# A change to a kernel

A Trainium2 kernel in raw Bass. Each change is traced through the code before it is run; then its result is given, and at the end why.

## The inputs

From the reference program:

~~~python
D_MODEL = 1024
BATCH = 1
SEQ = 256
DEPTH = 1
D_MIX = D_MODEL
MLSTM_WIDTH = D_MIX // 2
MLSTM_HEADS = 4
MLSTM_HEAD_DIM = MLSTM_WIDTH // MLSTM_HEADS
MLSTM_CHUNK = 64
CONV_WIDTH = 4
POOL_WIDTH = D_MIX - MLSTM_WIDTH
POOL_WINDOWS = (2, 4, 8, 16)
POOL_GROUPS = len(POOL_WINDOWS)
POOL_GROUP_DIM = POOL_WIDTH // POOL_GROUPS
N_IN = 4 * MLSTM_WIDTH + 2 * MLSTM_HEADS + POOL_WIDTH
N_EXPERTS = 32
TOP_K = 4
D_FF = D_MODEL
SWIGLU_LIMIT = 7.0
SWIGLU_ALPHA = 1.702
EXPERT_BLOCK = 128
EPS = 1e-5
FOX_HEADS = 8
FOX_HEAD_DIM = 128
FOX_WIDTH = FOX_HEADS * FOX_HEAD_DIM
FOX_BLOCK = 128
GDN_HEADS = 8
GDN_HEAD_K = 128
GDN_HEAD_V = 128
GDN_K_WIDTH = GDN_HEADS * GDN_HEAD_K
GDN_V_WIDTH = GDN_HEADS * GDN_HEAD_V
GDN_CONV = 4
GDN_CONV_CH = 2 * GDN_K_WIDTH + GDN_V_WIDTH
GDN_CHUNK = 64
D_FF_2 = 2816
FFN_CONV = 3
EPS_2 = 1e-6
D_IN = sum(IN_SIZES)
_drawn_inputs = setup_inputs
def setup_inputs(seed=0):
    out = dict(first_inputs(seed))
    for name, value in second_inputs(seed + 1).items():
        if name != "x":
            out[name + "_2"] = value
    return out
def setup_inputs(seed=0):
    import zlib
    import numpy as np
    out = dict(_drawn_inputs(seed))
    spreads = {}
    factors = {'ig_b': 64.0, 'b_gate': 8.0, 'b_up': 8.0, 'b_down': 8.0, 'gdn_norm_2': 3.723}
    for name, (base, spread) in spreads.items():
        noise = np.random.default_rng([zlib.crc32(name.encode()), seed]).standard_normal(out[name].shape)
        drawn = base * np.exp(spread * noise) if base else spread * noise
        out[name] = __import__('jax').numpy.asarray(drawn.astype(out[name].dtype))
    for name, factor in factors.items():
        out[name] = (out[name] * factor).astype(out[name].dtype)
    return out
~~~

## The kernel

This version passes the check below. Parts that the changes do not touch are left out, as marked.

~~~python
from contextlib import ExitStack
import numpy as np
import concourse.bass as bass
from concourse import mybir
F32 = mybir.dt.float32
F32R = mybir.dt.float32r
I32 = mybir.dt.int32
U32 = mybir.dt.uint32
ALU = mybir.AluOpType
ACT = mybir.ActivationFunctionType
AX = mybir.AxisListType
P = 128
D = 1024
S = 256
NT = S // P
KC = D // P
# ... lines 17 to 25 left out
    def __init__(self, sem, tag, buf, first=0, slots=SLOTS):
# ... lines 27 to 68 left out
    def moved(self, eng, key):
        b, n = self.at[key]
        eng.wait_ge(self.free[b], n + 1)
    def done(self, eng, key):
        self.take(eng, key)
class Units:
    BUFS = 4
    def __init__(self, sem, ring, banks, high, low, splits):
        self.sem, self.ring, self.banks, self.high, self.low = sem, ring, banks, high, low
        self.before = {who: len(splits.at[who]) for who in splits.at}
# ... lines 79 to 84 left out
    def raw(self, u):
        g, kind, q, _ = self.units[u]
        p = self.ring.slot(g)
# ... lines 88 to 108 left out
    def ahead(self, eng, who, n):
        for u in range(self.emitted.get(who, 0), min(n + self.BUFS, len(self.units))):
# ... lines 111 to 113 left out
            lo = self.buf(self.low, u).rearrange("p (c n) -> p c n", c=KC)
            if who == "high":
                if u >= self.BUFS:
                    self.used(eng, u - self.BUFS)
                eng.wait_ge(self.ring.loaded[g % self.ring.slots], landed_c(g))
# ... lines 119 to 124 left out
    def ready(self, pe, u):
        pe.wait_ge(self.sem("low%d_split" % (u % 2)), self.before["low%d" % (u % 2)] + u // 2 + 1)
    def freed(self, sp, g):
        for who in (0, 1):
            n = sum(w[0] <= g for w in self.units[who::2])
            sp.wait_ge(self.sem("low%d_split" % who), self.before["low%d" % who] + n)
class Splits:
    BUFS = 3
    BY_ONE = (4, 6, 8, 10, 12)
    def __init__(self, sem, ring, banks, high, low):
        self.sem, self.ring, self.banks, self.high, self.low = sem, ring, banks, high, low
# ... lines 136 to 141 left out
    def raw(self, u):
        g, kind, q, _ = self.units[u]
        p = self.ring.slot(g)
# ... lines 145 to 151 left out
    def lo(self, u):
        return self.part(self.low, u)
# ... lines 154 to 162 left out
    def ahead(self, eng, who, n):
        for u in range(self.emitted.get(who, 0), min(n, len(self.units))):
            self.emitted[who] = u + 1
            if who == "high":
# ... lines 167 to 172 left out
                self.ring.landed(eng, self.units[u][0])
# ... lines 174 to 188 left out
    def __init__(self, eng, sem, n=0):
        self.eng, self.sem, self.n = eng, sem, n
# ... lines 191 to 208 left out
def build(nc, A, out):
    top = ExitStack()
# ... lines 211 to 216 left out
    def sb(name, shape, dt=F32, stack=None):
        return (stack or top).enter_context(nc.sbuf_tensor(name, shape, dt))
    with top:
        ps = top.enter_context(nc.psum_tensor("ps", [P, 8, 512], F32))
        ring01 = sb("ring01", [P, 2, PIECE])
        x = sb("x", [P, NT, D])
        with ExitStack() as first:
            hTl_first = sb("hTl_first", [P, KC, S], F32R, first)
        xn = sb("xn", [P, NT, D])
        hT = sb("hT", [P, KC, S])
        ident = sb("ident", [P, P])
        tri = sb("tri", [P, P])
        ones = sb("ones", [P, 2 * P])
        stat = sb("stat", [P, 17])
        zeros = sb("zeros", [1, P])
        prow1 = sb("prow1", [P, P])
        prow2 = sb("prow2", [P, P])
        prm1 = sb("prm1", [P, P])
        prm2 = sb("prm2", [P, P])
        passes = sb("passes", [1, 2], I32)
        g2 = sb("g2", [P, KC])
        ab = top.enter_context(ExitStack())
        ring25 = sb("ring25", [P, 4, PIECE], stack=ab)
        extra = sb("extra", [P, 2, PIECE], stack=ab)
        with ExitStack() as first:
            sb("spare_first", [P, PIECE], stack=first)
            hTh_first = sb("hTh_first", [P, KC, S], F32R, first)
        spare = sb("spare", [P, 2, PIECE], stack=ab)
        with ExitStack() as first:
            high_first = sb("high_first", [P, Splits.BUFS, D], F32R, first)
            low_first = sb("low_first", [P, Splits.BUFS, D], F32R, first)
        last_spare = sb("last_spare", [P, PIECE], stack=ab)
        btab = sb("btab", [96, D], stack=ab)
        gain = sb("gain", [P, D], stack=ab)
        f8 = sb("f8", [P, NT, 8], stack=ab)
        pick = sb("pick", [P, NT, CAP], stack=ab)
        e4 = sb("e4", [P, NT, TOPK], stack=ab)
        iota_e = sb("iota_e", [P, NE], stack=ab)
        ustrict = sb("ustrict", [P, P], stack=ab)
        slot = sb("slot", [P, NT, NE], stack=ab)
        gate = sb("gate", [P, NT, NE], stack=ab)
        iota_cap = sb("iota_cap", [P, 2, CAP], stack=ab)
        fold = sb("fold", [P, 32], stack=ab)
        ring = Ring(sem, "ringA", (ring01, ring25), first=5)
        pieces = Pieces(sem, ring, extra, spare, last_spare)
        banks = Banks(sem, "bankA", ps)
        k = Kit(nc, sem, ident, ones, stat, x, xn, hT)
        splits = Splits(sem, ring, banks, high_first, low_first)
        with ExitStack() as a:
            phase_a(nc, A, sem, lambda n, s, dt=F32: sb(n, s, dt, a), ring, banks, k, locals())
        ringC = Ring(sem, "ringC", (ring01,), slots=2)
        banksC = Banks(sem, "bankC", ps)
        with ExitStack() as b:
            phase_b(nc, A, sem, lambda n, s, dt=F32: sb(n, s, dt, b), ring, banks, locals())
        ab.close()
        high = sb("high", [P, Units.BUFS, D], F32R)
        low = sb("low", [P, Units.BUFS, D], F32R)
        hTh = sb("hTh", [P, KC, S], F32R)
# ... lines 275 to 291 stand in the diff
    def __init__(self, nc, sem, ident, ones, stat, x, xn, hT):
        self.nc, self.sem, self.ident, self.ones, self.stat = nc, sem, ident, ones, stat
        self.x, self.xn, self.hT = x, xn, hT
    @staticmethod
    def nth(tag):
        return {"n1": 1, "n2": 2, "nm": 4, "nf": 5, "nn": 6, "fin": 8}[tag]
    @staticmethod
    def scaled(tag):
        return {"n1": 0, "n2": 2, "nm": 6, "nn": 8, "fin": 10}[tag]
    @staticmethod
    def squares_by(tag):
        return {"n1": (2,), "n2": (4, 6), "nm": (7, 8, 9), "nn": (12, 13), "fin": (15, 17)}[tag]
    @staticmethod
    def half_squares_by(tag):
        return {"n2": (3, 5), "nn": (10, 11), "fin": (14, 16)}[tag]
    def prepare(self, act):
        act.activation(self.stat[:, 16:17], self.ones[:, 0:1], ACT.Sqrt)
    def squares_of(self, act, t, h, n, junk):
        c = slice(h * D // 2, (h + 1) * D // 2)
        i = 4 * n + 2 * h + t
        act.activation(junk[:, t, c], self.x[:, t, c], ACT.Square, accum_out=self.stat[:, i:i + 1])\
            .then_inc(self.sem("norm_squares"), 1)
    def mean(self, v, chain, tag, c, r, eps):
        v.wait_ge(self.sem("norm_squares"), self.squares_by(tag)[0])
        v.tensor_scalar(c, c, 1.0 / D, eps, ALU.mult, ALU.add).then_inc(self.sem("norm_mean"), 1)
        v.wait_ge(self.sem("norm_root"), self.nth(tag))
    def squares(self, act, tag, n, junk, before=None):
        for t in range(NT):
            if before:
                before(t)
            act.activation(junk[:, t, :], self.x[:, t, :], ACT.Square,
                           accum_out=self.stat[:, 4 * n + t:4 * n + t + 1]).then_inc(self.sem("norm_squares"), 1)
    def root(self, act, tag, n):
        c = self.stat[:, 4 * n:4 * n + 2]
        act.wait_ge(self.sem("norm_mean"), self.nth(tag))
        act.activation(c, c, ACT.Sqrt).then_inc(self.sem("norm_root"), 1)
    def scale(self, v, chain, tag, n, eps, order=None):
        c = self.stat[:, 4 * n:4 * n + 2]
        r = self.stat[:, 4 * n + 2:4 * n + 4]
        self.mean(v, chain, tag, c, r, eps)
        chain(v.reciprocal(r, c))
        for t in range(NT):
            xs, xd = self.x[:, t, :], self.xn[:, t, :]
            if order:
                xs, xd = xs.rearrange("q (k p c) -> q k p c", k=2, c=4), order(xd)
            v.tensor_scalar(xd, xs, r[:, t:t + 1], None, ALU.mult).then_inc(self.sem("norm_scaled"), 1)
    def row_root(self, act, tag, n, t):
        c = self.stat[:, 4 * n + t:4 * n + t + 1]
        r = self.stat[:, 4 * n + 2 + t:4 * n + 3 + t]
        act.wait_ge(self.sem("norm_mean"), self.nth(tag) + t)
        act.wait_ge(self.sem("norm_squares"), self.squares_by(tag)[t])
        act.activation(c, r, ACT.Sqrt, bias=c, scale=1.0 / D).then_inc(self.sem("norm_root"), 1)
    def row_half(self, v, tag, n, t, eps):
        c = self.stat[:, 4 * n + t:4 * n + t + 1]
        v.wait_ge(self.sem("norm_squares"), self.half_squares_by(tag)[t])
# ... lines 347 to 385 left out
    def evacuate(self, v, banks, tag, g, pairs=range(KC // 2)):
# ... lines 387 to 398 left out
class Pieces:
# ... lines 400 to 405 left out
    def __init__(self, sem, ring, extra, spare, last_spare):
        self.loaded = ring.loaded + [sem("extra_loaded%d" % s) for s in range(2)]
        self.spare_loaded = sem("spare_loaded")
        self.before = [ring.nth(EXPERT + s) for s in range(SLOTS)] + [0, 0]
        self.places = [ring.slot(EXPERT + s) for s in range(SLOTS)] + [extra[:, s, :] for s in range(2)]
# ... lines 411 to 423 left out
    def load(self, sp, A, n, e, first=False):
# ... lines 425 to 437 left out
def load_half(sp, A, ring, m, h, e):
    g = EXPERT + 2 * m + h
    w = A[("w_gate", "w_up", "w_down")[m]][0]
    ring.load(sp, g, ring.slot(g).rearrange("p (c n) -> p c n", c=4),
              w[bass.ds(e, 1), h * 512:(h + 1) * 512, :].rearrange("a (c p) n -> p (a c) n", p=P))
def low_parts(k, v, banks, tag, g, high, low):
    for c in range(KC):
        bank = banks.take(v, (tag, c // 2))
        v.wait_ge(k.sem(tag + "_high"), c // 2 * 2 + 2)
        last = v.scalar_tensor_tensor(low[:, c, :], bank[:, c % 2 * S:(c % 2 + 1) * S], g[:, c:c + 1],
# ... lines 448 to 466 left out
def phase_a(nc, A, sem, sb, ring, banks, k, env):
    x, xn, hT, ident, tri, ustrict, ones = (env[n] for n in "x xn hT ident tri ustrict ones".split())
    prow1, prow2, prm1, prm2, slot, iota_cap, passes, f8, e4, iota_e, fold = (
        env[n] for n in "prow1 prow2 prm1 prm2 slot iota_cap passes f8 e4 iota_e fold".split())
# ... lines 471 to 526 left out
    def piece(g):
        return ring.slot(g).rearrange("p (c n) -> p c n", c=KC)
    with nc.Block() as block:
        @block.sync
        def _(sp):
# ... lines 532 to 542 left out
            for j, c0 in enumerate(IN_COLS):
                ring.load(sp, Q_ + j, piece(Q_ + j), w_in[:, c0:c0 + 512].rearrange("(c p) n -> p c n", p=P))
            for n in range(2):
                if n == 1:
                    banks.done(sp, ("qk", 1))
                ring.load(sp, OUT0 + n, piece(OUT0 + n),
# ... lines 549 to 568 left out
        @block.scalar
# ... lines 570 to 642 left out
        @block.gpsimd
# ... lines 644 to 684 left out
        @block.vector
        def _(v):
# ... lines 687 to 704 left out
            v.tensor_reduce(fold[:, :], ident[:, :].rearrange("p (g e) -> p e g", g=4), AX.X, ALU.add)\
# ... lines 706 to 866 left out
            chain(v.reduce_max(cm[:, 0:1], cnt[:, :], AX.X))
# ... lines 868 to 875 left out
        @block.tensor
        def _(pe):
# ... lines 878 to 995 left out
            def pooled_half(n, t):
                ring.landed(pe, OUT0 + n)
# ... lines 998 to 1062 left out
def phase_b(nc, A, sem, sb, ring, banks, env):
    x, xn, ident, ones, prm1, slot, gate, iota_cap, passes, btab, f8, e4, iota_e, fold = (
        env[n] for n in "x xn ident ones prm1 slot gate iota_cap passes btab f8 e4 iota_e fold".split())
# ... lines 1066 to 1107 left out
    with nc.Block() as block:
        @block.sync
        def _(sp):
# ... lines 1111 to 1136 left out
            load_c(sp, A, env["ringC"], 0)
            sp.wait_ge(sem("first_half_used1"), steps)
            load_c(sp, A, env["ringC"], 1)
        @block.vector
# ... lines 1141 to 1226 left out
        @block.scalar
# ... lines 1228 to 1257 left out
        @block.tensor
# ... lines 1259 to 1341 left out
HG = 4
# ... lines 1343 to 1353 left out
def load_c(sp, A, ring, g):
    name, c0 = PIECES_C[g]
    ring.load(sp, g, ring.slot(g).rearrange("p (c n) -> p c n", c=KC),
# ... lines 1357 to 1364 left out
def plan_units(units):
# ... lines 1366 to 1370 left out
    for hg in range(2):
        for w in ("gq", "gk", "gv", "fq", "fk"):
            piece("columns", (None, (w, hg, 0), None, (w, hg, 1)))
        for w in ("fv", "gz"):
# ... lines 1375 to 1388 left out
def first_columns(pe, units, banks, u, key, xh, xl, high_ready, low_ready):
# ... lines 1390 to 1392 left out
    wl = [units.buf(units.low, u + i) for i in range(2)]
# ... lines 1394 to 1412 left out
def columns(pe, units, banks, u, keys, xh, xl, before=None, first=None):
    if first:
        first_columns(pe, units, banks, u, keys[0], xh, xl, *first)
    for q in range(2 if first else 0, 4):
# ... lines 1417 to 1420 left out
        wl = units.buf(units.low, u + q)
# ... lines 1422 to 1425 left out
            w = slice(c * P, (c + 1) * P)
            pe.matmul(out, wh[:, w], xh[:, c, :], start=c == 0, stop=False)
            pe.matmul(out, wh[:, w], xl[:, c, :], start=False, stop=False)
        units.ready(pe, u + q)
        for c in range(KC):
            last = pe.matmul(out, wl[:, c * P:(c + 1) * P], xh[:, c, :], start=False, stop=c == KC - 1)
        units.finish(last, u + q)
def rows(pe, units, banks, u, keys, xh, xl, before=None):
    bank = [banks.claim(pe, key) for key in keys]
    for q in range(4):
        if before:
            before(q)
        wh = units.buf(units.high, u + q).rearrange("p (c n) -> p c n", c=2)
        wl = units.buf(units.low, u + q).rearrange("p (c n) -> p c n", c=2)
        units.high_ready(pe, u + q)
        for t in range(NT):
            a = slice(t * P, (t + 1) * P)
            for c in range(2):
                kc = 2 * q + c
                pe.matmul(bank[t], xh[:, kc, a], wh[:, c, :], start=kc == 0, stop=False)
                pe.matmul(bank[t], xl[:, kc, a], wh[:, c, :], start=False, stop=False)
        units.ready(pe, u + q)
        for t in range(NT):
            a = slice(t * P, (t + 1) * P)
            for c in range(2):
                kc = 2 * q + c
                last = pe.matmul(bank[t], xh[:, kc, a], wl[:, c, :], start=False, stop=kc == KC - 1)
            if q == 3 and t == 0:
                banks.filled(last, keys[0])
        units.finish(last, u + q)
def rows_in_turn(pe, units, banks, u, keys, xh, xl):
    for t in range(NT):
        bank = banks.claim(pe, keys[t])
        a = slice(t * P, (t + 1) * P)
        for kc in range(KC):
            q, c = kc // 2, kc % 2
            if t == c == 0:
                units.ready(pe, u + q)
            wh = units.buf(units.high, u + q)[:, c * 512:(c + 1) * 512]
            wl = units.buf(units.low, u + q)[:, c * 512:(c + 1) * 512]
            pe.matmul(bank, xh[:, kc, a], wh, start=kc == 0, stop=False)
            pe.matmul(bank, xh[:, kc, a], wl, start=False, stop=False)
            last = pe.matmul(bank, xl[:, kc, a], wh, start=False, stop=kc == KC - 1)
            if t and c:
                units.finish(last, u + q)
        if t == 0:
            banks.filled(last, keys[0])
def load_up(sp, A, ring, j):
    w = A["w_up_2"][0].rearrange("(c p) (h n) -> p c h n", p=P, h=2)
    dst = ring.slot(UP0 + j).rearrange("p (c h n) -> p c h n", c=KC, h=2)
    for h in range(2):
        ring.load(sp, UP0 + j, dst[:, :, h, :], w[:, :, h, j * 2 * P:(j + 1) * 2 * P])
def load_down(sp, A, ring, j):
    n = min(4, FF_CHUNKS - 4 * j)
# ... lines 1480 to 1486 stand in the diff
    rb = sb("rb", [8, 3])
    rowp = sb("rowp", [8, 2, S])
    both_rows = sb("both_rows", [LOW_ROW + 8, 3, S], F32R)
    row_high, row_low = both_rows[0:8], both_rows[LOW_ROW:LOW_ROW + 8]
    sel = sb("sel", [LOW_ROW + 8, 8, P], F32R)
    ident_r = sb("ident_r", [P, P], F32R)
    GC, BETA, NEGC = range(3)
    temp = xn[0:8, :, :].rearrange("p t (a s) -> p (t a) s", s=S)
    TA, TB, TC, TD, TE, BEG, KD, TF = range(8)
    cols = sb("cols", [P, 6, 8])
    lm = sb("lm", [P, P])
    same = sb("same", [P, LEVELS - 2, P])
    AT_odd = sb("AT_odd", [P, LEVELS - 2, NT, HG, H])
    gT = sb("gT2", [P, 3, HG, S])
    fqk = hT[:, :, :].rearrange("p (a h) s -> p a h s", a=2)
    X, fv = env["X"], env["fv"]
    gz = sb("gz", [P, NT, 512])
    XT = sb("XT", [P, NT, HG, P])
    work = sb("work", [P, 2, NT, HG * P])
    ATm = work[:, 0]
    prod, oddT = (work[:, 1, i].rearrange("p (h n) -> p h n", h=HG) for i in range(2))
    prod_last = work[:, 0, 0].rearrange("p (t h n) -> p t h n", t=NT, h=HG)
    natural = XT.rearrange("p t h n -> p (t h) n").rearrange("p (h t) n -> p h t n", t=NT)
    inverse = X
    def kept(l, odd):
        half = (X, XT)[(l - 1) % 2].rearrange("p t h n -> p (t h n)")[:, odd * HG * P:(odd + 1) * HG * P]
        return half.rearrange("p (h t n) -> p h t n", h=HG, t=NT)
    def two(i):
        return slice(2 * i, 2 * i + 2)
    def split_again(ap, l):
        return ap.rearrange("p h t n -> p (h t n)").rearrange("p (m o r) -> p m o r", o=2, r=1 << l)
    def next_columns(l, i, odd):
        if l + 1 == LAST:
            flat = natural[:, two(i)].rearrange("p h t n -> p (h t n)")
            return flat.rearrange("p (m o q r) -> p m o q r", m=4, o=2, q=2)[:, :, :, odd, :]
        half = (X, XT)[l % 2].rearrange("p t h n -> p (t h n)").rearrange("p (o q) -> p o q", o=2)
        mine = half[:, :, 2 * P * i:2 * P * (i + 1)].rearrange("p o (m q r) -> p m o q r", q=2, r=1 << l)
        return mine[:, :, :, odd, :]
    AT = xn[:, 0, :].rearrange("p (t h n) -> p t h n", t=NT, h=HG)
    attnT = xn[:, 1, :].rearrange("p (t h n) -> p t h n", t=NT, h=HG)
    def sq(j):
        return (X, XT)[j // 2][:, j % 2].rearrange("p h n -> p (h n)")
    vb = sb("vb", [P, NT, HG, P])
    wg2 = X.rearrange("p t h n -> p (t h) n")
    wg2_high, wg2_low = (yf[0][:, 4 * i:4 * i + 4, :].rearrange("p c (a n) -> p (c a) n", a=2) for i in range(2))
    kbg = sb("kbg", [P, HG, P])
    kdec = sb("kdec", [P, HG, P])
    egb = sb("egb", [P, HG, P])
    tok = egb[:, 0:2, :].rearrange("p a n -> p (a n)")
    u = gT[:, 2].rearrange("p h (t n) -> p t h n", t=NT)
    wTn = sb("wTn", [P, HG, P])
    state = sb("state", [P, HG, P])
    o = gT[:, 1].rearrange("p h (t n) -> p t h n", t=NT)
    osum = sb("osum", [P, NT, HG])
    prob = work[:, :, :, :].rearrange("p a t n -> p (a t n)")[:, 0:HG * 384].rearrange("p (h n) -> p h n", h=HG)
    probT = hT[:, :, :].rearrange("p c s -> p (c s)")[:, 0:HG * 384].rearrange("p (h n) -> p h n", h=HG)
    negmask = sb("negmask", [P, P], F32R)
    fmax = sb("fmax", [P, HG, NT])
    fsum = sb("fsum", [P, HG, NT])
    banks.plan(*[("nm", j) for j in range(4)], "rt", ("rw", 0), ("rw", 1))
    for hg in range(2):
        banks.plan(("gq", hg, 0), ("gq", hg, 1), *([("oT", 0, 0), ("oT", 0, 1)] if hg else []),
                   ("gk", hg, 0), ("gk", hg, 1),
                   ("gv", hg, 0), ("gv", hg, 1), *([] if hg else ["cols"]),
                   ("fq", hg, 0), ("fq", hg, 1), *[("ss", hg, j) for j in range(4)], *[("rb", hg, h) for h in range(HG)],
                   ("fk", hg, 0), ("fk", hg, 1), *[("kq", hg, h) for h in range(HG)],
                   *[(w, hg, t) for w in ("kt", "vt") for t in range(NT)],
                   ("fv", hg, 0), ("fv", hg, 1), *[("x1", hg, t) for t in range(NT)],
                   ("gz", hg, 0), ("gz", hg, 1))
        for l in range(1, LAST):
            banks.plan(*[(w, hg, l, i) for w in ("tr", "t1", "xx") for i in range(2)])
            banks.skip(2)
        banks.plan(*[(w, hg, LAST, i) for w in ("tr", "t1", "xt") for i in range(2)])
        banks.skip(2)
        banks.plan(*[("lo", hg, h) for h in range(HG)], ("u0", hg), ("wT", hg), ("st", hg), ("o0", hg), ("u1", hg),
                   *[("pt", hg, h) for h in range(HG)], ("o1", hg), ("pv", hg, 0), ("pv", hg, 1))
    banks.plan(*[(w, 0, j) for w in ("gf", "gg") for j in range(2)], ("oT", 1, 0), ("oT", 1, 1),
               ("bf", 0, 0), ("bf", 0, 1))
    sgf, sgg = X.rearrange("p t h n -> p t (h n)"), fv
# ... lines 1566 to 1572 stand in the diff
                sp.dma_start(rb[:, i:i + 1], A[name].rearrange("a h -> h a")).then_inc(sem("rb_in"), 16)
            for h, prow in enumerate((prow1, prow2)):
                for i in range(3):
                    sp.dma_start(prow[FF_CHUNKS * i:FF_CHUNKS * (i + 1), :],
                                 A["ffn_conv_w_2"][0, i, h * FF_CHUNKS * P:(h + 1) * FF_CHUNKS * P]
                                 .rearrange("(c p) -> c p", p=P)).then_inc(sem("taps_in"), 16)
            sp.wait_ge(sem("wg2_zeroed"), 1)
            for i, c0 in enumerate((FF, GA, GA + 8)):
                sp.dma_start(wg2[:, :, 32 * i:32 * i + 8], A["w_in_2"][0][:, c0:c0 + 8].rearrange("(c p) n -> p c n", p=P))\
                    .then_inc(sem("wg2_in"), 16)
            for g in range(2, 14 + 4):
                units.freed(sp, g - 2)
                load_c(sp, A, ring, g)
        @block.scalar
        def _(act):
            chain = Chain.after(act, sem, "act", env["counted"])
            def ahead(n):
                units.ahead(act, "high", n)
            ahead(-2)
            high_parts(k, act, banks, "nm", prm2[:, 0:8], hTh)
            ahead(0)
            act.wait_ge(sem("wg2_in"), 48)
            act.copy(wg2_high, wg2).then_inc(sem("wg2_high"), 1)
            k.root(act, "nf", 2)
            def gate_columns():
                bank = banks.take(act, "rt")
                banks.release(act.copy(tok[:, :], bank[:, 0:S]), "rt")
            def gate_rows():
                act.wait_ge(sem("rb_in"), 48)
                chain(act.activation(rb[:, 1:2], rb[:, 1:2], ACT.Exp))
                banks.moved(act, ("rw", 0))
                for a, b in ((TA, TC), (TB, TD)):
                    chain(act.activation(temp[:, b, :], temp[:, a, :], ACT.Abs))
                    chain(act.activation(temp[:, b, :], temp[:, b, :], ACT.Exp, scale=-1.0))
                ahead(6)
                for b in (TC, TD):
                    act.activation(temp[:, b, :], temp[:, b, :], ACT.Ln, bias=1.0).then_inc(sem("rows_ln"), 1)
                bank = banks.take(act, ("rw", 1))
                banks.release(act.activation(rowp[:, BETA, :], bank[0:8, 0:S], ACT.Sigmoid), ("rw", 1))
                ahead(8)
                act.wait_ge(sem("gc_rows"), 2)
                act.activation(temp[:, BEG, P:S], rowp[:, GC, P:S], ACT.Exp).then_inc(sem("eg_rows"), 1)
                act.activation(temp[:, KD, 0:P], temp[:, KD, 0:P], ACT.Exp).then_inc(sem("eg_rows"), 1)
                banks.moved(act, ("rw", 1))
                act.wait_ge(sem("consts2"), 2)
                act.copy(row_high[:, GC:BETA + 1, :], rowp[:, :, :]).then_inc(sem("row_high"), 1)
                act.copy(row_high[:, NEGC, :], temp[:, TB, :]).then_inc(sem("row_high"), 1)
            def delta_high(hg):
                for j in range(2):
                    bank = banks.take(act, ("oT", hg, j))
                    act.activation(yg[0][:, HG * hg + 2 * j:HG * hg + 2 * j + 2, :],
                                   bank.rearrange("p (h s) -> p h s", h=2), ACT.Copy, scale=prm2[:, 16:17])\
                        .then_inc(sem("yg_high"), 1)
            for hg in range(2):
                u0 = UNITS_GROUP * hg
# ... lines 1628 to 1674 left out
                for t in range(NT):
                    ahead(u0 + 20 + (3, 4)[t])
                    bank = banks.take(act, ("fv", hg, t))
                    banks.release(act.copy(fv[:, t, :], bank), ("fv", hg, t))
# ... lines 1679 to 1736 left out
                for j in range(2):
                    bank = banks.take(act, ("pv", hg, j))
                    act.copy(yf[0][:, HG * hg + 2 * j:HG * hg + 2 * j + 2, :], bank.rearrange("p (h s) -> p h s", h=2))\
# ... lines 1740 to 1754 left out
        @block.gpsimd
        def _(g):
# ... lines 1757 to 1759 left out
            g.memset(X[:, :, :, :], 0.0).then_inc(sem("wg2_zeroed"), 1)
# ... lines 1761 to 1770 left out
            for l in range(1, LAST):
                b = 1 << l
                block = same[:, l - 1, :].rearrange("p (m r) -> p m r", r=b)
                chain(g.affine_select(out=block, in_=block, compare_op=ALU.is_ge, fill=0.0, base=0,
                                      pattern=[[-b, P // b], [0, b]], channel_multiplier=1))
                chain(g.affine_select(out=block, in_=block, compare_op=ALU.is_ge, fill=0.0, base=b - 1,
# ... lines 1777 to 1818 left out
        @block.vector
        def _(v):
# ... lines 1821 to 1877 left out
            def delta_low(hg):
                for j in range(2):
                    bank = banks.take(v, ("oT", hg, j))
                    v.wait_ge(sem("yg_high"), 2 * hg + j + 1)
                    c = slice(HG * hg + 2 * j, HG * hg + 2 * j + 2)
                    last = v.scalar_tensor_tensor(yg[1][:, c, :], bank.rearrange("p (h s) -> p h s", h=2), prm2[:, 16:17],
                                                  yg[0][:, c, :].bitcast(F32), ALU.mult, ALU.subtract)
                    banks.release(last, ("oT", hg, j))
            for hg in range(2):
# ... lines 1887 to 1977 left out
                for h in range(HG):
                    bank = banks.take(v, ("lo", hg, h))
                    chain.mark(v.tensor_reduce(fmax[:, h, 0:1], bank[:, 0:P], AX.X, ALU.max, negate=True))
                    v.tensor_reduce(fmax[:, h, 1:2], bank[:, S:2 * S], AX.X, ALU.max, negate=True)\
# ... lines 1982 to 1988 left out
                def attention_low():
                    for j in range(2):
# ... lines 1991 to 1993 left out
                        last = v.tensor_tensor(yf[1][:, c, :], bank.rearrange("p (h s) -> p h s", h=2),
                                               yf[0][:, c, :].bitcast(F32), ALU.subtract)
                        banks.release(last, ("pv", hg, j))
                for t in range(NT):
# ... lines 1998 to 2001 left out
                    chain(v.tensor_reduce(osum[:, t, :], vb[:, t], AX.X, ALU.add))
# ... lines 2003 to 2015 left out
        @block.tensor
        def _(pe):
# ... lines 2018 to 2082 left out
            def outputs_transposed(hg):
                pe.wait_ge(sem("o_done"), NT * hg + NT)
                for j in range(2):
                    bank = banks.claim(pe, ("oT", hg, j))
# ... lines 2087 to 2089 left out
                    banks.filled(last, ("oT", hg, j))
            for hg in range(2):
# ... lines 2092 to 2136 left out
                both_t(u0 + 20, "fv", hg)
# ... lines 2138 to 2187 left out
                    halves = {h: banks.claim(pe, ("lo", hg, h)).rearrange("p (t s) -> p t s", t=NT) for h in pair}
                    for h in pair:
                        pe.matmul(halves[h], sel[:, HG * hg + h, :],
                                  both_rows[:, NEGC, :].unsqueeze(1).to_broadcast([LOW_ROW + 8, NT, S]),
                                  start=True, stop=False)
                    for h in pair:
                        for t in range(NT):
                            pe.matmul(halves[h][:, t, t * P:(t + 1) * P], ident_r[:, :], negmask[:, :], start=False,
                                      stop=False)
                    for h in pair:
                        for t in range(NT):
                            last = pe.matmul(halves[h][:, t, 0:(t + 1) * P], fqk[:, 0, h, t * P:(t + 1) * P],
                                             fqk[:, 1, h, 0:(t + 1) * P], start=False, stop=t == NT - 1)
                        banks.filled(last, ("lo", hg, h))
                for t in range(NT):
                    banks.moved(pe, ("kt", hg, t))
                    banks.moved(pe, ("vt", hg, t))
                    banks.moved(pe, ("xt", hg, LAST, t))
                def per_head(key, *terms):
                    bank = banks.claim(pe, key)
                    for h in range(HG):
                        for i, (a, b) in enumerate(terms):
                            last = pe.matmul(bank[:, h * P:(h + 1) * P], a[:, h, :], b[:, h, :], start=i == 0,
                                             stop=i == len(terms) - 1)
                    banks.filled(last, key)
                per_head(("u0", hg), (inverse[:, 0], vb[:, 0]))
                per_head(("wT", hg), (kbg, inverse[:, 1]))
                banks.moved(pe, ("u0", hg))
                per_head(("st", hg), (kdec, u[:, 0]))
                pe.wait_ge(sem("attn_masked"), 4 * hg + 4)
                per_head(("o0", hg), (attnT[:, 0], u[:, 0]))
                banks.moved(pe, ("wT", hg))
                banks.moved(pe, ("st", hg))
                per_head(("u1", hg), (inverse[:, 1], vb[:, 1]), (wTn, state))
                for h in range(HG):
                    pe.wait_ge(sem("prob"), 4 * hg + h + 1)
                    bank = banks.claim(pe, ("pt", hg, h))
                    pe.transpose(bank[:, 0:P], prob[:, h, 0:P], ident[:, :])
                    pe.transpose(bank[:, P:S], prob[:, h, P:S], ident[:, :])
                    last = pe.transpose(bank[:, S:384], prob[:, h, S:384], ident[:, :])
                    banks.filled(last, ("pt", hg, h))
                banks.moved(pe, ("u1", hg))
                pe.wait_ge(sem("qdec"), 4 * hg + 4)
                per_head(("o1", hg), (egb, state), (attnT[:, 1], u[:, 1]))
                for t in range(NT):
                    banks.moved(pe, ("fv", hg, t))
                for j in range(2):
                    bank = banks.claim(pe, ("pv", hg, j))
                    for h in (2 * j, 2 * j + 1):
                        banks.moved(pe, ("pt", hg, h))
                        c = bank[:, (h % 2) * S:(h % 2 + 1) * S]
                        pe.matmul(c, fv[:, 0, h * P:(h + 1) * P], probT[:, h, 0:S], start=True, stop=False)
                        last = pe.matmul(c[:, P:S], fv[:, 1, h * P:(h + 1) * P], probT[:, h, S:384], start=False, stop=True)
                    banks.filled(last, ("pv", hg, j))
            both_f(UNITS_E, "gf", 0)
# ... lines 2243 to 2249 stand in the diff
    mix_high = sb("mix_high", [P, KC, S], F32R)
    mix_low = sb("mix_low", [P, KC, S], F32R)
    part = sb("part", [P, 2, 512])
    for n in range(2):
        banks.plan(*[(w, n, j) for w in ("gf", "gg", "bf", "bg")[3 * (n == 0):] for j in range(2)])
    banks.plan(*[("out", n, t) for n in range(2) for t in range(NT)])
    banks.plan("taps", *[("nn", j) for j in range(4)], ("up", 0, 0), ("up", 0, 1))
# ... lines 2257 to 2263 stand in the diff
                units.freed(sp, g - 2)
                if g < UP0:
                    load_c(sp, A, ring, g)
                else:
                    load_up(sp, A, ring, g - UP0)
        @block.scalar
        def _(act):
            for n in range(2):
                u0 = UNITS_E + 16 * n
                if n:
                    for w, buf in (("gf", sgf), ("gg", sgg)):
                        for j in range(2):
                            units.ahead(act, "high", u0 + 4 * (w == "gg") + 2 * j + 2)
                            bank = banks.take(act, (w, n, j))
                            if w == "gf":
                                banks.moved(act, ("bf", 0, j))
                            else:
                                act.wait_ge(sem("mixed"), j + 1)
                            banks.release(act.activation(buf[:, j, :], bank, ACT.Sigmoid), (w, n, j))
                    for j in range(2):
                        units.ahead(act, "high", u0 + 8 + 2 * j + 2)
                for j in range(2):
                    units.ahead(act, "high", u0 + 12 + 2 * j + 2)
                    act.wait_ge(sem("mixed"), 2 * n + j + 1)
                    act.copy(flat(mix_high, n, j), part[:, j, :]).then_inc(sem("mix_high"), 1)
            units.ahead(act, "high", UNITS_OUT + 4)
            k.prepare(act)
            for n in range(2):
                for t in range(NT):
                    banks.moved(act, ("out", n, t))
                    k.squares_of(act, t, n, 0, junk)
                    if n:
                        k.row_root(act, "nn", 0, t)
                        units.ahead(act, "high", UNITS_OUT + 7 + t)
            high_parts(k, act, banks, "nn", prm2[:, 8:16], hTh)
            units.ahead(act, "high", 4 * UP0 + 3)
        @block.gpsimd
        def _(g):
            units.ahead(g, "low1", 4 * UP0 + 3)
        @block.vector
        def _(v):
            def ahead(n):
                units.ahead(v, "low0", n)
            for n in range(2):
                u0 = UNITS_E + 16 * n
                for j in range(2):
                    ahead(u0 + 8 + 2 * j + 2)
                    bank = banks.take(v, ("bf", n, j))
                    banks.moved(v, ("gf", n, j))
                    if n:
                        v.wait_ge(sem("mix_low"), j + 1)
                    banks.release(v.tensor_tensor(part[:, j, :], sgf[:, j, :], bank, ALU.mult), ("bf", n, j))
                for j in range(2):
                    ahead(u0 + 12 + 2 * j + 2)
                    bank = banks.take(v, ("bg", n, j))
                    banks.moved(v, ("gg", n, j))
                    last = v.tensor_tensor(sgg[:, j, :], sgg[:, j, :], bank, ALU.mult)
                    banks.release(last, ("bg", n, j))
                    banks.moved(v, ("bg", n, j))
                    v.tensor_tensor(part[:, j, :], part[:, j, :], sgg[:, j, :], ALU.add).then_inc(sem("mixed"), 1)
                for j in range(2):
                    v.wait_ge(sem("mix_high"), 2 * n + j + 1)
                    v.tensor_tensor(flat(mix_low, n, j), part[:, j, :], flat(mix_high, n, j).bitcast(F32),
                                    ALU.subtract).then_inc(sem("mix_low"), 1)
            chain = Chain.after(v, sem, "dve", env["counted"])
            for n in range(2):
                for t in range(NT):
                    if n == 0:
                        ahead(UNITS_OUT + 3 + t)
                    else:
                        k.row_half(v, "nn", 0, t, EPS2)
                    bank = banks.take(v, ("out", n, t))
                    xs = x[:, t, n * 512:(n + 1) * 512]
                    banks.release(v.tensor_tensor(xs, xs, bank, ALU.add), ("out", n, t))
                    if n:
                        k.row_scale(v, chain, "nn", 0, t)
                        ahead(UNITS_OUT + 6 + 2 * t)
            low_parts(k, v, banks, "nn", prm2[:, 8:16], hTh, hTl)
            units.ahead(v, "low0", 4 * UP0 + 3)
        @block.tensor
        def _(pe):
            for n in range(2):
                u0 = UNITS_E + 16 * n
                for i, w in enumerate(("gf", "gg", "bf", "bg")):
                    if n == 0 and i < 3:
                        continue
                    xh, xl = ((hTh, hTl), (hTh, hTl), yf, yg)[i]
                    columns(pe, units, banks, u0 + 4 * i, [(w, n, j) for j in range(2)], xh, xl)
            rows(pe, units, banks, UNITS_OUT, [("out", 0, t) for t in range(NT)], mix_high, mix_low,
                 lambda q: pe.wait_ge(sem("mix_low"), q + 1))
            rows_in_turn(pe, units, banks, UNITS_OUT + 4, [("out", 1, t) for t in range(NT)], mix_high, mix_low)
            pe.wait_ge(sem("taps_in"), 16 * 6)
            bank = banks.claim(pe, "taps")
            for h in range(2):
                n = 3 * FF_CHUNKS
                last = pe.transpose(bank[:, h * n:(h + 1) * n], (prow1, prow2)[h][0:n, :], ident[0:n, 0:n])
            banks.filled(last, "taps")
            k.row_transposes(pe, banks, "nn", 0)
            keep_busy(pe, banks.claim(pe, ("up", 0, 0)), ones, 6)
            clear(pe, banks.claim(pe, ("up", 0, 0)), env["zeros"], ones)
# ... lines 2364 to 2370 stand in the diff
    act_low = sb("act_low", [P, FF_CHUNKS, S], F32R)
    taps = sb("taps", [P, 2, 3 * FF_CHUNKS])
    cv = sb("cv", [P, 2, 2, 2, S])
    gain = sb("gain_final", [P, D])
    res = xn
    U0 = 4 * UP0
    UD = U0 + 4 * NUP
# ... lines 2378 to 2384 stand in the diff
                units.freed(sp, g - 2)
                if g < DOWN0:
                    load_up(sp, A, ring, g - UP0)
                else:
                    load_down(sp, A, ring, g - DOWN0)
                if g == UP0 + 3:
                    sp.dma_start(gain[:, :], A["norm_final_2"].unsqueeze(0).to_broadcast([P, D]))\
                        .then_inc(sem("norm_final_in"), 16)
            for t in range(NT):
                for n in range(2):
                    sp.wait_ge(sem("norm_scaled"), k.scaled("fin") + 2 * t + n + 1)
                    c = slice(n * 512, (n + 1) * 512)
                    sp.dma_start(out[0, t * P:(t + 1) * P, c], res[:, t, c]).then_inc(sem("out_stored"), 16)
            sp.wait_ge(sem("out_stored"), 16 * 2 * NT)
        @block.scalar
        def _(act):
            flat = hT[:, :, :].rearrange("p (t c) n -> p t (c n)", t=NT)
            for j in range(NUP):
                units.ahead(act, "high", U0 + 4 * j + 2)
                if j:
                    act.wait_ge(sem("up_act"), j)
                    act.copy(act_high[:, 2 * j - 2:2 * j, :], cv[:, (j - 1) % 2, 1]).then_inc(sem("act_high"), 1)
                units.ahead(act, "high", U0 + 4 * j + 4)
                banks.moved(act, ("up", j, 0))
                act.activation(cv[:, j % 2, 0], cv[:, j % 2, 0], ACT.Silu).then_inc(sem("up_silu"), 1)
            act.wait_ge(sem("up_act"), NUP)
            act.copy(act_high[:, 2 * NUP - 2:2 * NUP, :], cv[:, (NUP - 1) % 2, 1]).then_inc(sem("act_high"), 1)
            units.ahead(act, "high", len(units.units))
            k.prepare(act)
            for t in range(NT):
                for n in range(2):
                    act.wait_ge(sem("down_added"), 2 * t + n + 1)
                    k.squares_of(act, t, n, 1, flat)
                k.row_root(act, "fin", 1, t)
        @block.gpsimd
        def _(g):
            units.ahead(g, "low1", U0 + 4)
            for j in range(NUP):
                units.ahead(g, "low1", U0 + 4 * j + 6)
                g.wait_ge(sem("act_high"), j + 1)
                g.tensor_tensor(act_low[:, 2 * j:2 * j + 2, :], cv[:, j % 2, 1],
                                act_high[:, 2 * j:2 * j + 2, :].bitcast(F32), ALU.subtract).then_inc(sem("act_low"), 1)
            units.ahead(g, "low1", len(units.units))
        @block.vector
        def _(v):
            chain = Chain.after(v, sem, "dve", env["counted"])
            bank = banks.take(v, "taps")
            last = v.tensor_copy(taps[:, :, :], bank[:, 0:6 * FF_CHUNKS].rearrange("p (h n) -> p h n", h=2))
            banks.release(last, "taps")
            banks.moved(v, "taps")
            for j in range(NUP):
                if j >= 2:
                    v.wait_ge(sem("act_low"), j - 1)
                for h in range(2):
# ... lines 2439 to 2474 left out
        @block.tensor
        def _(pe):
# ... lines 2477 to 2479 left out
            def down(c, t, n):
                a = slice(t * P, (t + 1) * P)
                wh = units.buf(units.high, UD + c)[:, n * 512:(n + 1) * 512]
                wl = units.buf(units.low, UD + c)[:, n * 512:(n + 1) * 512]
# ... lines 2484 to 2513 left out
    arrays, A = {}, {}
# ... lines 2515 to 2517 left out
        A[name] = nc.dram_tensor(f"in_{name}", a.shape, mybir.dt.from_np(a.dtype), kind="ExternalInput").ap()
# ... lines 2519 to 2522 left out
~~~

## The check

Each version is built for the chip and then run in the instruction-level simulator with its race detector on. The run must end, and the outputs must be finite and agree with the reference within bounds. A version can fail by a data race, a semaphore race, a deadlock, NaN or inf, wrong values, a read of memory that it has not written, or a refusal by the build. The simulator fills memory that was never written with NaN and refuses most reads of bytes that still belong to an earlier tile.

## Change 1, to the kernel above

~~~diff
--- before.py
+++ after.py
@@ -275,17 +275,18 @@
         hTl = sb("hTl", [P, KC, S], F32R)
         units = Units(sem, ringC, banksC, high, low, splits)
         plan_units(units)
-        with ExitStack() as ce:
-            yf = [sb("yf_" + w, [P, KC, S], F32R, ce) for w in ("high", "low")]
-            yg = [sb("yg_" + w, [P, KC, S], F32R, ce) for w in ("high", "low")]
-            X = sb("X", [P, NT, HG, P], stack=ce)
-            fv = sb("fv", [P, NT, 512], stack=ce)
-            with ExitStack() as c:
-                phase_c(nc, A, sem, lambda n, s, dt=F32: sb(n, s, dt, c), ringC, banksC, k, locals())
-            with ExitStack() as e:
-                phase_e(nc, A, sem, lambda n, s, dt=F32: sb(n, s, dt, e), ringC, banksC, k, locals())
-        with ExitStack() as d:
-            phase_d(nc, A, out, sem, lambda n, s, dt=F32: sb(n, s, dt, d), ringC, banksC, k, locals())
+        with nc.Block() as block:
+            with ExitStack() as ce:
+                yf = [sb("yf_" + w, [P, KC, S], F32R, ce) for w in ("high", "low")]
+                yg = [sb("yg_" + w, [P, KC, S], F32R, ce) for w in ("high", "low")]
+                X = sb("X", [P, NT, HG, P], stack=ce)
+                fv = sb("fv", [P, NT, 512], stack=ce)
+                with ExitStack() as c:
+                    phase_c(nc, A, sem, lambda n, s, dt=F32: sb(n, s, dt, c), ringC, banksC, k, locals(), block)
+                with ExitStack() as e:
+                    phase_e(nc, A, sem, lambda n, s, dt=F32: sb(n, s, dt, e), ringC, banksC, k, locals(), block)
+            with ExitStack() as d:
+                phase_d(nc, A, out, sem, lambda n, s, dt=F32: sb(n, s, dt, d), ringC, banksC, k, locals(), block)
 P1 = dict(norm1_g=0, norm2_g=8, head_norm_g=16, pool_scale=20, conv_w=24)
 P2 = dict(norm_mix_2=0, norm_ffn_2=8, gdn_norm_2=16, gdn_conv_w_2=17)
 class Kit:
@@ -1480,7 +1481,7 @@
     ring.load(sp, DOWN0 + j, ring.slot(DOWN0 + j).rearrange("p (c n) -> p c n", c=4)[:, 0:n, :],
               A["w_down_2"][0][4 * j * P:(4 * j + n) * P, :].rearrange("(c p) n -> p c n", p=P))
 LOW_ROW = 32
-def phase_c(nc, A, sem, sb, ring, banks, k, env):
+def phase_c(nc, A, sem, sb, ring, banks, k, env, block):
     x, xn, hT, ident, tri, ones, prm2, units, hTh, hTl, yf, yg, prm1, prow1, prow2, stat = (
         env[n] for n in "x xn hT ident tri ones prm2 units hTh hTl yf yg prm1 prow1 prow2 stat".split())
     eps2 = sb("eps2", [P, 1])
@@ -1566,7 +1567,7 @@
     def heads(bank):
         return bank.rearrange("p (h n) -> p h n", h=HG)
     flat = hT[:, :, :].rearrange("p (t c) n -> p t (c n)", t=NT)
-    with nc.Block() as block:
+    if True:
         @block.sync
         def _(sp):
             for i, name in enumerate(("fox_f_bias_2", "gdn_a_log_2", "gdn_dt_bias_2")):
@@ -2243,7 +2244,7 @@
             both_f(UNITS_E + 4, "gg", 0)
             outputs_transposed(1)
             columns(pe, units, banks, UNITS_E + 8, [("bf", 0, j) for j in range(2)], *yf)
-def phase_e(nc, A, sem, sb, ring, banks, k, env):
+def phase_e(nc, A, sem, sb, ring, banks, k, env, block):
     x, hT, ident, ones, prm2, prow1, prow2, units, hTh, hTl, yf, yg = (
         env[n] for n in "x hT ident ones prm2 prow1 prow2 units hTh hTl yf yg".split())
     sgf, sgg = env["X"].rearrange("p t h n -> p t (h n)"), env["fv"]
@@ -2257,7 +2258,7 @@
     junk = hT[:, :, :].rearrange("p (t c) n -> p t (c n)", t=NT)
     def flat(ap, n, j):
         return ap[:, 4 * n + 2 * j:4 * n + 2 * j + 2, :].rearrange("p h s -> p (h s)")
-    with nc.Block() as block:
+    if True:
         @block.sync
         def _(sp):
             for g in range(18, UP0 + 3):
@@ -2364,7 +2365,7 @@
             k.row_transposes(pe, banks, "nn", 1)
             columns(pe, units, banks, 4 * UP0, [("up", 0, h) for h in range(2)], hTh, hTl,
                     None, splits_ready(k, pe, banks, "nn"))
-def phase_d(nc, A, out, sem, sb, ring, banks, k, env):
+def phase_d(nc, A, out, sem, sb, ring, banks, k, env, block):
     x, xn, hT, ident, prm2, prow1, prow2, units, hTh, hTl = (
         env[n] for n in "x xn hT ident prm2 prow1 prow2 units hTh hTl".split())
     act_high = sb("act_high", [P, FF_CHUNKS, S], F32R)
@@ -2378,7 +2379,7 @@
     for j in range(1, NUP):
         banks.plan(("up", j, 0), ("up", j, 1))
     banks.plan(*[("dn", t, n) for t in range(NT) for n in range(2)])
-    with nc.Block() as block:
+    if True:
         @block.sync
         def _(sp):
             for g in range(UP0 + 3, DOWN0 + NDOWN):
~~~

### Trace

1. Hunks, in order.
   - Top level: one `nc.Block()` now encloses phases C, E and D. The stacks that allocate `yf`, `yg`, `X`, `fv` and the phase locals open and close inside it.
   - `phase_c`, `phase_e` and `phase_d` gain a `block` parameter.
   - Three `with nc.Block() as block:` lines become `if True:`.
   - No engine instruction, semaphore value, shape or bank plan changes. What disappears is the block end between C and E and between E and D. Each engine's stream now runs directly from one phase into the next.

2. Builder question: can one Block take a second and third `@block.scalar`? The excerpt does not show the Block class, and the Trainium skill does not say. Each body closes over its own phase's names, and bank plans are made before the bodies that use them. Nothing printed shows a refusal. SBUF peaks are unchanged, because the stacks nest as before.

3. Aliasing from C to E. After `yf`, `yg`, `X` and `fv` (4·8192 + 2·4096 = 40960 bytes), C's locals begin.
   - E's `mix_high` takes 40960..49152, `mix_low` 49152..57344 and `part` 57344..61440. These cover `rowp`, `both_rows`, `sel`, `ident_r` and what follows them.
   - `part` is first written by Vector after `banks.take(v, ("bf", 0, j))`. PE fills bf after all of C's earlier matmuls, and the Trainium skill (TensorE) states that matmuls complete in program order. PE's reads of those tables are therefore over.
   - `mix_high` waits on `mixed`, which follows `("bg", 0, j)`. That is later still, so PE readers are closed. GpSimd's last accesses in C are left out.

4. Aliasing from E to D, in bytes from the same base.
   - `act_high` 0..22528, `act_low` 22528..45056, `taps` 45056..45584, `cv` 45600..53792, `gain` 53792..57888.
   - `taps` lies on `mix_high`. Vector writes it after `banks.take(v, "taps")`, and PE fills that after `rows_in_turn`, the last reader of `mix_high`. Ordered.
   - `cv` follows an `("up", 0, h)` bank, later on PE. Ordered.

5. The `gain` DMA. It covers the tail of `mix_low` and 544 bytes of `part`.
   - At g = UP0+3 the queue runs `units.freed(sp, UP0 + 1)`, which waits for low splits through unit 4·UP0+7.
   - The high split of that unit runs `self.used(eng, u - self.BUFS)`, so it waits for PE to finish unit 4·UP0+3. That unit belongs to the first up columns, after the out rows.
   - The chain also needs the low split to follow its high split; that line is left out, though the subtraction needs the high part. `part` was read before `mix_low` was counted. This closes on that basis.

6. `act_high` and `act_low` over `yf`, `yg`, `X` and `fv`: both come after `up_act`, which comes after the up banks. PE's bf and bg reads, and Vector's use of `sgf` and `sgg`, are earlier. Closed.

7. `hT`, `xn`, `stat`.
   - E's `squares_of` writes `hT` after `banks.moved(act, ("out", n, t))`, which is past the PE reads of `fqk` and `probT`.
   - `xn` is rewritten after out row t, also past the PE reads of `attnT`.
   - Norm counters rise cumulatively: nn squares 12 and 13, fin 15 and 17, nn scaled up to 10, fin from 11. No count is reset at a block end in the printed lines.

8. Now values rather than freed space: which tensor written in C is first read in E?
   - PE in C ends with gg, `outputs_transposed(1)`, then `columns(... ("bf", 0, j) ..., *yf)`.
   - PE in E skips i < 3 when n = 0. Its first work is `columns(pe, units, banks, UNITS_E + 12, [("bg", 0, 0), ("bg", 0, 1)], *yg)`, with `before` None.
   - `yg[1]` for chunks 4..7 is written by Vector in `delta_low(1)`, after taking `("oT", 1, j)` and waiting `yg_high` 3 and 4.
   - What does PE wait for before reading `xl[:, 4, :]`?

9. Bank claims. The order before bg is gf0, gf1, gg0, gg1, oT(1,0), oT(1,1), bf0, bf1: eight entries. If banks rotate over the eight in `ps`, bg0 reuses gf0's bank and bg1 gf1's, never an oT bank. Vector's `banks.release(last, ("oT", hg, j))` is then not what the claim waits on. The first out tiles would reach them only later.

10. Unit waits. In `columns`, `pe.matmul(out, wh[:, w], xl[:, c, :], ...)` stands before `units.ready(pe, u + q)`.
    - For q = 0, u = UNITS_E+12 (even), the low0 wait, which Vector increments, therefore comes after `xl` has been read for all c = 0..7.
    - Only a high-split wait can precede it. Scalar makes that split, and it orders `delta_high`, not Vector's `delta_low`.

11. Earlier waits in bf: PE waited low0 for units UNITS_E+8 and +10. Do these carry `delta_low(1)`?
    - `Units.ahead` emits up to n + 4, so `ahead(UNITS_E + 8)` emits +8..+11. Of PE's work the high split of +11 needs only unit +7, the last gg unit, which PE finishes before it transposes oT.
    - Emission before taking `("oT", 1, j)` is thus possible. E's first Vector call, `ahead(u0 + 10)`, begins at +12 if C stopped there.
    - The lines placing `delta_low(1)` in C's Vector stream are left out. If it follows those splits, nothing printed joins it to PE's bg reads.

12. Cross-check on a middle case: `delta_low(0)` belongs with group 1's gq slot, and group 1 has many PE waits on Vector afterwards, so chunks 0..3 are ordered. The last trip, hg = 1, has no such tail. The old block end stood exactly between `delta_low(1)` and PE's first read of `yg`, and bg was the one column set held back to E. E's `mix_low` reads, by contrast, have an explicit `before`.

13. Weighing. The freed-memory overlays traced close. The open access is `yg_low[:, 4:8]`: a Vector write against a PE read, with no wait in E's printed code. It depends on the unseen position of `delta_low(1)` relative to the low0 splits of +8 and +10. The bytes are already-written SBUF from an earlier use or unwritten, and if Vector's write comes before the read, as the bf matmuls in between make likely, an order check would meet the unordered pair. The forecast is a data race, with moderate confidence. A pass would need those splits to follow `delta_low(1)`.

Verdict before the run: it fails with a data race (chance of passing: 39 in 100).

### Result

The version failed with a data race.

~~~text
RaceCondition: Single-core race (core 0)
READ(yg_low) without proper synchronization with prior op WRITE(yg_low) which is DVE instruction #920, but this READ is only synchronized with DVE instructions through #919.
Prior Instruction I-5502 : DVE TensorScalarPtr wait:S[yg_high]>=3 out=[dt.float32r@yg_low_set+1024:[[2048, 128], [1, 512]]] in=[dt.float32@ps_set+3072:[[4096, 128], [1, 512]], dt.float32@prm2_set+16:[[128, 128], [1, 1]], dt.float32@yg_high_set+1024:[[2048, 128], [1, 512]]] op0=AluOpType.mult reverse0=False op1=AluOpType.subtract reverse1=False apply_transpose=False is_tensor_scalar_addr=False is_scalar_tensor_tensor=True is_tensor_tensor_scan=False negate_second_output=False  update:S[bankC_free6]++1
Current Instruction I-8328 :  PE Matmult out=[dt.float32@ps_set+1024:[[4096, 128], [1, 256]]] in=[dt.float32r@yg_low_set+1024:[[2048, 128], [1, 256]], dt.float32r@high_set+512:[[4096, 128], [1, 128]]] start_tensor_calc=False stop_tensor_calc=False tile_size=(128, 128) tile_position=(0, 0) 
~~~

## Trying a fix

Steps 8 to 13 found it: DVE #920 is `delta_low(1)`, j = 0, writing `yg_low` at +1024, chunk 4. PE I-8328 is the bg matmul, ordered only through #919. PE needs both `("oT", 1, j)` releases, the first on `bankC_free6`, before reading `yg`.

~~~diff
--- before.py
+++ after.py
@@ -2245,4 +2245,6 @@
             outputs_transposed(1)
             columns(pe, units, banks, UNITS_E + 8, [("bf", 0, j) for j in range(2)], *yf)
+            for j in range(2):
+                banks.moved(pe, ("oT", 1, j))
 def phase_e(nc, A, sem, sb, ring, banks, k, env, block):
     x, hT, ident, ones, prm2, prow1, prow2, units, hTh, hTl, yf, yg = (
~~~

`banks.release` rides on the Vector instruction that writes `yg_low`, so two `banks.moved` waits order both halves before bg, and `yg_high` through Vector's own wait. The oT banks are filled before bf, and their next claims come later on PE, so neither a deadlock nor a semaphore race is expected. The remaining risk is another access that the removed block ends ordered, hidden in left-out lines; the printed overlays look closed. Chance of passing: 79 in 100.

The patched version passed the check.

The pass confirms that PE's two waits order all of `yg_low[:, 4:8]` before bg, and that the check finds no further fault behind it; the patched version was not run on a chip. The patch cures the fault and keeps the shared block. It gives up the possible overlap of `delta_low(1)` with bg's matmuls on chunks 0 to 3. Both waits placed directly before the `xl` matmul of chunk 4 should keep that possible; this was not run.

## Why change 1 failed

The rule is in the message and in the Trainium skill's architecture page: engines run independently and synchronise only through semaphores. Before the change, the end of phase C's `nc.Block()` stood between Vector's write and PE's read and ordered them. A chip could therefore read stale `yg_low`. No run shows how often (not run), and the bf matmuls in between make it a matter of timing.

The trace in hindsight. The trace's forecast was right, by the right cause. Steps 8 to 11 decided it: `xl` is read before `units.ready`, and no earlier PE wait carries `delta_low(1)`.

Step 9 is false in "The first out tiles would reach them only later". After bg on banks 2 and 3 come gf(1) on 4 and 5, then `("gg", 1, 0)` and `("gg", 1, 1)` on 6 and 7. The first out tiles take 4 and 5. The finding is untouched.

Steps 10 and 11 rested on left-out lines: the high-split wait and the place of `delta_low(1)` in Vector's stream. The limit at #919 settles that no wait reached #920. Step 2's doubt is settled as well, since the build accepted the shared block. Step 3 left GpSimd's last accesses open, and the patched version shows no race there.

To carry over. When a block end between phases is removed, check each tensor that the earlier phase produces and the later one reads, not only reused space. Find the wait before the first read that counts the last writer, directly or through a chain of waits on other engines, and check whether a weights wait comes after that read.
